# A change to a kernel

A Trainium2 kernel in Tile. Each change is traced through the code before it is run; then its result is given, and at the end why.

## The inputs

From the reference program:

~~~python
D_MODEL = 2048
BATCH = 1
SEQ = 128
DEPTH = 1
DEC_BATCH = 1
DEC_SEQ = 512
PAST_LEN = 256
GRID_W = 64
N_HEADS_A = 8
HEAD_K = 128
HEAD_V = 128
WIDTH_A = N_HEADS_A * HEAD_V
N_GROUPS_B = 8
GROUP_C = 128
WIDTH_B = N_GROUPS_B * GROUP_C
MIX_WIDTH = WIDTH_A + WIDTH_B
SGU_CHUNK = 128
DELTA_CHUNK = 64
SHORT_CONV = 5
FFN_CONV = 3
D_FF = 5632
N_MOD = 6
EPS = 1e-6
QK_WIDTH = N_HEADS_A * HEAD_K
QKV_WIDTH = 2 * QK_WIDTH + WIDTH_A
IN_OFFSETS = (QKV_WIDTH, QKV_WIDTH + WIDTH_A, QKV_WIDTH + WIDTH_A + 2 * N_HEADS_A,
              QKV_WIDTH + WIDTH_A + 4 * N_HEADS_A, QKV_WIDTH + WIDTH_A + 4 * N_HEADS_A + WIDTH_B)
P_IN = QKV_WIDTH + WIDTH_A + 4 * N_HEADS_A + 2 * WIDTH_B
kernel_name = "hybrid_gdn_gmlp_flow_step"
_first_inputs = setup_inputs
_narrow_inputs = setup_inputs
~~~

The reference program's inputs, by name, type and shape:

~~~text
x_prompt: float32 [1, 128, 2048]
x_sample: float32 [1, 512, 2048]
state_fwd: float32 [1, 1, 8, 128, 128]
state_bwd: float32 [1, 1, 8, 128, 128]
c: float32 [1, 2048]
c_ctx: float32 [2048]
w_ada: float32 [1, 2048, 12288]
b_ada: float32 [1, 12288]
norm1_w: float32 [1, 2048]
w_in: float32 [1, 2048, 6176]
conv_a_w: float32 [1, 1, 5, 3072]
a_log: float32 [1, 2, 8]
dt_bias: float32 [1, 2, 8]
gdn_norm_w: float32 [1, 128]
sgu_norm_w: float32 [1, 1024]
sgu_w: float32 [1, 8, 128, 128]
sgu_b: float32 [1, 8, 128]
w_out: float32 [1, 2048, 2048]
norm2_w: float32 [1, 2048]
w_up: float32 [1, 2048, 11264]
ffn_conv_w: float32 [1, 3, 3, 11264]
ffn_conv_b: float32 [1, 11264]
w_down: float32 [1, 5632, 2048]
final_norm_w: float32 [2048]
~~~

## The kernel

This version passes the check below. Parts that the changes do not touch are left out, as marked.

~~~python
from contextlib import ExitStack
import concourse.bass as bass
import concourse.tile as tile
from concourse import mybir
from concourse._compat import with_exitstack
F32 = mybir.dt.float32
F32R = mybir.dt.float32r
AF = mybir.ActivationFunctionType
ALU = mybir.AluOpType
PSUM = bass.MemoryType.PSUM
DRAM = bass.MemoryType.DRAM
D = 2048
KD = 16
TL, TC = 512, 128
T = TL + TC
HALF = 320
H = 8
NF = 44
EPS = 1e-6
CTX_OFF = 516
CONV_LEN = 644
ROWS, GW = 8, 64
LOG = False
class Light:
    def __init__(self, gen, deps=(), lat=0.0):
        self.gen, self.deps, self.lat = gen, deps, lat
        self.ready, self.done = None, None
class Weave:
    def __init__(self):
        self.t = 0.0
        self.lights = []
    def add(self, gen, deps=(), lat=0.0):
        x = Light(gen, deps, lat)
        self.lights.append(x)
        return x
    def _ready(self, x):
        if x.ready is None:
            if any(d.done is None for d in x.deps):
                return None
            x.ready = max([self.t if not x.deps else 0.0] + [d.done for d in x.deps]) + x.lat
        return x.ready
    def _advance(self, x):
        try:
            pe, lat = next(x.gen)
            self.t += pe
            x.ready = self.t + lat
        except StopIteration:
            x.done = self.t
            self.lights.remove(x)
    def poll(self):
        again = True
        while again:
            again = False
            for x in self.lights:
                r = self._ready(x)
                if r is not None and r <= self.t:
                    self._advance(x)
                    again = True
                    break
    def heavy(self, cost):
        self.t += cost
        self.poll()
    def finish(self, *xs):
        t0 = self.t
        while any(x.done is None for x in xs):
            rs = [(self._ready(x), n) for n, x in enumerate(self.lights)]
            r, n = min((r, n) for r, n in rs if r is not None)
            self.t = max(self.t, r)
            self._advance(self.lights[n])
        if LOG and self.t > t0 + 0.5:
            print(f"forced: {t0:.1f} -> {self.t:.1f}")
class Mark:
    def __init__(self, done=None):
        self.done = done
@with_exitstack
def hybrid_step_kernel(ctx: ExitStack, tc: tile.TileContext, i, o):
    nc = tc.nc
    V, S, G, PE, SY = nc.vector, nc.scalar, nc.gpsimd, nc.tensor, nc.sync
    ctx.enter_context(tc.manual_schedule())
    const = ctx.enter_context(tc.tile_pool(name="const", bufs=1))
    actp = ctx.enter_context(tc.tile_pool(name="act", bufs=16))
    wp = ctx.enter_context(tc.tile_pool(name="w", bufs=3))
    dram = ctx.enter_context(tc.tile_pool(name="dram", bufs=1, space=DRAM))
    psA = ctx.enter_context(tc.tile_pool(name="psA", bufs=2, space=PSUM))
    ps1 = ExitStack()
    psG = ps1.enter_context(tc.tile_pool(name="psG", bufs=3, space=PSUM))
    psB = ps1.enter_context(tc.tile_pool(name="psB", bufs=1, space=PSUM))
    wv = Weave()
    def gbank():
        return psG.tile([128, 512], F32, tag="g", name="g")
    def cload(name, shape):
        t = const.tile(shape, F32, name=name)
        SY.dma_start(out=t, in_=i[name])
        return t
    reqs = []
    def want(src, n):
        reqs.append((src, n))
    KP = 512
    for e in range(8):
        want(i["w_sv0"][e], KP)
        if e >= 4:
            want(i["w_h"][e - 4, 0], KP)
    for j in range(4):
        want(i["w_h"][j, 1], KP)
    for m in range(4, 32):
        for hf in range(2):
            want(i["w_h"][m, hf], KP)
    for ci in range(2):
        for pc in range(8):
            want(i["w_sv12"][ci, pc], 272)
    for nm, n in (("w_u", 8), ("w_out", KD)):
        for m in range(n):
            for hf in range(2):
                want(i[nm][m, hf], KP)
    for g in range(NF // 4):
        for n in range(4):
            for m in (2 * (4 * g + n), 2 * (4 * g + n) + 1):
                for hf in range(2):
                    want(i["w_up"][m, hf], KP)
            if n == 0 and g:
                for dp in range(8):
                    want(i["w_down"][g - 1, dp], KP)
    for dp in range(8):
        want(i["w_down"][NF // 4 - 1, dp], KP)
    raws, pieces = {}, {}
    nxt = {"raw": 0, "conv": 0, "use": 0}
    def load_to(r):
        while nxt["raw"] <= min(r, len(reqs) - 1):
            src, n = reqs[nxt["raw"]]
            raw = wp.tile([128, 1024], F32, tag="wraw", name="wraw")
            SY.dma_start(out=raw[:, :2 * n], in_=src)
            raws[nxt["raw"]] = raw
            nxt["raw"] += 1
    def conv_to(p):
        while nxt["conv"] <= min(p, 2 * len(reqs) - 1):
# ... lines 136 to 139 left out
            hi = wp.tile([128, KP], F32R, tag="whi", name="whi", bufs=4)
            lo = wp.tile([128, KP], F32R, tag="wlo", name="wlo", bufs=4)
# ... lines 142 to 147 left out
    def piece():
        p = nxt["use"]
        nxt["use"] += 1
        conv_to(p + 2)
        load_to(p // 2 + 2)
        return pieces.pop(p)
    def new_act(k):
        return (actp.tile([128, T + 2], F32R, tag="ahi", name=f"ahi{k}"),
                actp.tile([128, T + 2], F32R, tag="alo", name=f"alo{k}"))
    def split(src, k):
        hi, lo = new_act(k)
        S.activation(out=hi[:, :T], in_=src, func=AF.Copy)
        V.tensor_tensor(out=lo[:, :T], in0=src, in1=hi[:, :T].bitcast(F32), op=ALU.subtract)
        return hi, lo
    def mm3(outs, wh, wl, xs, first, last, ext=0):
        for n, (a, b) in enumerate(((wl, xs[0]), (wh, xs[1]), (wh, xs[0]))):
            for hh in range(2):
                c = slice(hh * HALF, (hh + 1) * HALF + hh * ext)
                PE.matmul(out=outs[hh], lhsT=a, rhs=b[:, c], start=first and n == 0, stop=last and n == 2)
    def kprod(outs, acts, k0, k1, first, last, ext=0):
        for k in range(k0, k1):
            if k % 4 == 0:
                hi, lo = piece()
            c = slice(k % 4 * 128, (k % 4 + 1) * 128)
            mm3(outs, hi[:, c], lo[:, c], acts[k], first and k == k0, last and k == k1 - 1, ext)
            yield 0.82
    def pa_tile():
        pt = psA.tile([128, 2, 512], F32, tag="pA", name="pA")
        return pt, [pt[:, 0, :HALF], pt[:, 1, :HALF]]
    def proj(acts, k0=0, k1=KD, after=None):
        pt, outs = pa_tile()
        for k, c in enumerate(kprod(outs, acts, k0, k1, True, True), k0):
            wv.heavy(c)
            if after is not None:
                after(k)
        return pt
    c_pad = cload("c_pad", [128, KD, 32])
    S.activation(out=c_pad, in_=c_pad, func=AF.Silu)
    mods = const.tile([128, 6, KD, 2], F32, name="mods")
    scm = const.tile([128, 2, KD, 2], F32, name="scm")
    CH = [[(0, 2 * e), (0, 2 * e + 1), (1, 2 * e), (1, 2 * e + 1)] for e in range(8)]
# ... lines 189 to 193 left out
    cs = {}
    def ada_load_to(p, pool, last):
        while acur["n"] <= min(p, last):
            n = acur["n"]
            w = pool.tile([128, 2, 512], F32, tag="wada", name="wada")
            SY.dma_start(out=w, in_=i["w_ada"][n // 8, n % 8].rearrange("p (a b) -> p a b", a=2))
            aw[n] = w
            acur["n"] += 1
    def ada_piece(pa, ch, pc):
        w = aw.pop(ch * 8 + pc)
        for a in range(2):
            k = pc * 2 + a
            r = 32 * (k % 4)
            PE.matmul(out=pa[r:r + 32, :], lhsT=c_pad[:, k, :], rhs=w[:, a, :],
                      start=k < 4, stop=k >= 12, skip_group_check=True)
    def ada_finish(pa, ch, pool):
        asb = pool.tile([128, 512], F32, tag="asb", name="asb")
        S.activation(out=asb, in_=pa, func=AF.Copy)
        def rest():
# ... lines 213 to 216 left out
            am = pool.tile([128, 4, 2], F32, tag="am", name="am")
# ... lines 218 to 233 left out
    def ada_light(ch0, ch1, pool, spool, gap):
        for ch in range(ch0, ch1):
            pa = psB.tile([128, 512], F32, tag="pa", name="pa")
            for pc in range(8):
                ada_load_to(ch * 8 + pc + 1, pool, ch1 * 8 - 1)
                ada_piece(pa, ch, pc)
                yield 0.43, gap
            rest = ada_finish(pa, ch, spool)
            yield 0.0, 1.5
            rest()
            yield 0.43, gap
    def bcast_row(cols, get):
        a, b = get(), get()
        for c in range(5):
            PE.matmul(out=a[:, c * 128:(c + 1) * 128] if c < 4 else b[:, :128],
                      lhsT=cols[:, c:c + 1].to_broadcast([128, 128]), rhs=cs["ident"],
                      start=True, stop=True)
        return a, b
    def col_sums(acc, get):
        ps = get()
        for c in range(5):
            PE.matmul(out=ps[:, c:c + 1], lhsT=acc[:, c * 128:(c + 1) * 128], rhs=cs["ones"][:, 0:1],
                      start=True, stop=True)
        return ps
    def rsqrt5(ps, scale, eps, pool):
        r = pool.tile([128, 5], F32, tag="rs", name="rs")
        V.tensor_scalar(out=r, in0=ps[:, 0:5], scalar1=scale, scalar2=eps, op0=ALU.mult, op1=ALU.add)
        r2 = pool.tile([128, 5], F32, tag="rs2", name="rs2")
        G.tensor_tensor(out=r2, in0=r, in1=cs["mhalf"][:, 0:5], op=ALU.pow)
        return r2
    def sumsq(acc, src, first, pool, tag="sq"):
        if first:
            S.activation(out=acc, in_=src, func=AF.Square)
        else:
            sq = pool.tile([128, T], F32, tag=tag, name="sq")
            S.activation(out=sq, in_=src, func=AF.Square)
            V.tensor_tensor(out=acc, in0=acc, in1=sq, op=ALU.add)
    svss = const.tile([128, 5, 3], F32, name="svss")
    def sv_outs(n, get):
        a0, _ = pa_tile()
        a1, _ = pa_tile()
        g = get()
        return [a0[:, 0, :n], a0[:, 1, :n], a1[:, 0, :n], a1[:, 1, :n], g[:, :n]]
    def sv_k(outs, k, acts, wts, n):
        hi, lo = wts
        for t in range(5):
            tk = slice(t * 128, (t + 1) * 128)
            xh, xl = acts[k][0][:, tk], acts[k][1][:, tk]
            PE.matmul(out=outs[t], lhsT=xh, rhs=lo, start=k == 0, stop=False)
            PE.matmul(out=outs[t], lhsT=xh, rhs=hi, start=False, stop=False)
            PE.matmul(out=outs[t], lhsT=xl, rhs=hi, start=False, stop=k == KD - 1)
            yield 3 * n / 2400.0
    def sv_finish(outs, ci, col0, n, skip, get):
        for t in range(5):
            g = get()[:, :n]
            S.activation(out=g, in_=outs[t][:, skip:skip + n], func=AF.Gelu_apprx_tanh)
            G.dma_start(out=svd[:, t, col0:col0 + n], in_=g)
            S.activation(out=outs[t][:, skip:skip + n], in_=g, func=AF.Square, accum_out=svss[:, t, ci:ci + 1])
    mixd = dram.tile([KD, 128, T], F32, name="mixd")
    svd = dram.tile([128, 5, 1024], F32, name="svd")
    gcd = dram.tile([80, 128], F32, name="gcd")
    pard = dram.tile([4, 128, 2, HALF], F32, name="pard")
    lbd = dram.tile([2, 128, 160], F32, name="lbd")
    abr = const.tile([128, 5, 32], F32, name="abr")
    hs = []
    with tc.tile_pool(name="start", bufs=1) as sp, tc.tile_pool(name="start2", bufs=2) as sp2, \
            tc.tile_pool(name="start7", bufs=6) as sp7:
        xs, xq = [], []
        for q in range(4):
            t = sp.tile([128, 4, T], F32, name=f"xq{q}")
            SY.dma_start(out=t, in_=i["xT"][:, q * 4:(q + 1) * 4, :])
            xq.append(t)
        cs["ident"] = cload("ident", [128, 128])
        ada_load_to(4, sp7, 63)
        for nm, sh in (("b_ada", [128, 6, KD]), ("n1w", [128, KD])):
            cs[nm] = cload(nm, sh)
        load_to(0)
        for nm, v, n in (("ones", 1.0, 128), ("half", 0.5, 8), ("mhalf", -0.5, 8)):
            cs[nm] = const.tile([128, n], F32, name=nm)
            V.memset(cs[nm], v)
        for nm, sh in (("dmask", [128, 2, 128]), ("n2w", [128, KD]), ("a_log", [128, 16]),
                       ("dt_bias", [128, 16]), ("i16", [128, 16]), ("rmask", [128, 2]), ("lv", [128, 32]),
                       ("nl32", [128, 32]), ("i32", [128, 32]), ("conv_a", [128, 24, 5]),
                       ("gdn_w", [128, 1]), ("sgu_nw", [128, 8])):
            cs[nm] = cload(nm, sh)
        acc = sp.tile([128, T], F32, name="acc")
        for q in range(4):
            for a in range(4):
                xs.append(xq[q][:, a, :])
                sumsq(acc, xq[q][:, a, :], q + a == 0, sp2)
        pa0 = psB.tile([128, 512], F32, tag="pa", name="pa")
        for pc in range(2):
            ada_load_to(pc + 4, sp7, 63)
            ada_piece(pa0, 0, pc)
        r2 = rsqrt5(col_sums(acc, gbank), 1.0 / D, EPS, sp)
        bc = bcast_row(r2, gbank)
        bcs = sp.tile([128, T], F32, name="bcs")
        V.tensor_copy(out=bcs[:, :TL], in_=bc[0])
        V.tensor_copy(out=bcs[:, TL:], in_=bc[1][:, :TC])
        for k in range(2):
            V.tensor_tensor(out=xs[k], in0=xs[k], in1=bcs, op=ALU.mult)
        def modulate_k(k):
            x = xs[k]
            if k > 1:
                V.tensor_tensor(out=x, in0=x, in1=bcs, op=ALU.mult)
            for seg, r in ((slice(0, TL), 0), (slice(TL, T), 1)):
                V.tensor_scalar(out=x[:, seg], in0=x[:, seg], scalar1=scm[:, 0, k, r:r + 1],
                                scalar2=mods[:, 0, k, r:r + 1], op0=ALU.mult, op1=ALU.add)
            hs.append(split(x, k))
        pend = []
        outs = None
        def half_tile(j):
            pt, po = pa_half()
            for _ in kprod(po, hs, 0, 8, True, True):
                yield
            par = wp.tile([128, 1024], F32, tag="wraw", name="par")[:, 0:T].rearrange("p (a b) -> p a b", a=2)
            for hh in range(2):
                S.activation(out=par[:, hh, :], in_=pt[hh][:, :HALF], func=AF.Copy)
            G.dma_start(out=pard[j], in_=par)
        def pa_half():
            pt = [gbank(), gbank()]
            return pt, [p[:, :HALF] for p in pt]
        gq = []
        def g0():
            gq.append(0)
            return xq[3].rearrange("p a b -> p (a b)")[:, 480 * len(gq) - 480:480 * len(gq)]
        def sv_stage(e):
            for a in range(2):
                wts = piece()
                for _ in sv_k(outs, 2 * e + a, hs, wts, KP):
                    yield
            if e == 7:
                for t in range(5):
                    V.tensor_copy(out=abr[:, t, :], in_=outs[t][:, 0:32])
                sv_finish(outs, 0, 0, 480, 32, g0)
            if e >= 4:
                yield from half_tile(e - 4)
        def work(n):
            for _ in range(n):
                while pend:
                    if next(pend[0], 1) is None:
                        break
                    pend.pop(0)
        for e in range(8):
            pa = psB.tile([128, 512], F32, tag="pa", name="pa") if e else pa0
            for pc in range(8):
                if e or pc > 1:
                    ada_load_to(e * 8 + pc + 4, sp7, 63)
                    ada_piece(pa, e, pc)
                if pc == 3 and e:
                    if outs is None:
                        outs = sv_outs(KP, gbank)
                    pend.append(sv_stage(e - 1))
                work(3)
            rest = ada_finish(pa, e, sp2)
# ... lines 389 to 397 left out
    for nm in ("gc", "neg", "es", "egl", "beta"):
        gate[nm] = const.tile([128, 5, 2, H], F32, name=nm)
    dmask = cs["dmask"]
    def gates(gp):
        tri = hp.tile([128, 10, 128], F32, tag="DT", name="tri")[:, 0:4, :]
        G.dma_start(out=tri, in_=i["tri"])
        alog, dtb = cs["a_log"], cs["dt_bias"]
        yield 0.0, 0.0
        a = gp.tile([128, 5, 16], F32, name="a")
        V.tensor_tensor(out=a, in0=abr[:, :, 0:16], in1=dtb.unsqueeze(1).to_broadcast([128, 5, 16]),
                        op=ALU.add)
        e = gp.tile([128, 5, 16], F32, name="e")
        S.activation(out=e, in_=a, func=AF.Abs)
        S.activation(out=e, in_=e, func=AF.Exp, scale=-1.0)
        z = gp.tile([128, 5, 16], F32, name="z")
        V.tensor_scalar(out=z, in0=e, scalar1=2.0, scalar2=None, op0=ALU.add)
        V.reciprocal(out=z, in_=z)
        V.tensor_tensor(out=z, in0=z, in1=e, op=ALU.mult)
        z2 = gp.tile([128, 5, 16], F32, name="z2")
        V.tensor_tensor(out=z2, in0=z, in1=z, op=ALU.mult)
        p = gp.tile([128, 5, 16], F32, name="p")
        V.tensor_scalar(out=p, in0=z2, scalar1=1.0 / 17, scalar2=None, op0=ALU.mult)
        for n in (15, 13, 11, 9, 7, 5, 3):
            V.scalar_tensor_tensor(out=p, in0=p, scalar=1.0 / n, in1=z2, op0=ALU.add, op1=ALU.mult)
        V.scalar_tensor_tensor(out=p, in0=p, scalar=1.0, in1=z, op0=ALU.add, op1=ALU.mult)
        V.tensor_scalar(out=a, in0=a, scalar1=0.0, scalar2=None, op0=ALU.max)
        V.scalar_tensor_tensor(out=a, in0=p, scalar=2.0, in1=a, op0=ALU.mult, op1=ALU.add)
        S.activation(out=alog, in_=alog, func=AF.Exp)
        gl = gp.tile([128, 5, 2, H], F32, name="gl")
        V.scalar_tensor_tensor(out=gl.rearrange("p c d h -> p c (d h)"), in0=a, scalar=-1.0,
                               in1=alog.unsqueeze(1).to_broadcast([128, 5, 16]),
                               op0=ALU.mult, op1=ALU.mult)
        b = gate["beta"].rearrange("p c d h -> p c (d h)")
        S.activation(out=b, in_=abr[:, :, 16:32], func=AF.Exp, scale=-1.0)
        V.tensor_scalar(out=b, in0=b, scalar1=1.0, scalar2=None, op0=ALU.add)
        V.reciprocal(out=b, in_=b)
# ... lines 434 to 440 left out
        V.tensor_copy(out=gate["gc"], in_=pv[0])
        ghc = gp.tile([128, H, 5, 2], F32, name="ghc")
        for d in range(2):
            V.tensor_copy(out=ghc[:, :, :, d], in_=gate["gc"][:, :, d, :].rearrange("p c h -> p h c"))
        S.activation(out=gate["neg"], in_=pv[0], func=AF.Exp)
        V.tensor_scalar(out=gate["neg"], in0=gate["neg"], scalar1=-1.0, scalar2=None, op0=ALU.mult)
        S.activation(out=gate["es"], in_=pv[1], func=AF.Exp)
        S.activation(out=gate["egl"], in_=pv[2], func=AF.Exp)
        yield 1.1, 2.5
        pt = gbank()
        PE.transpose(out=pt[:80, :128], in_=ghc.rearrange("p h c d -> p (h c d)"), identity=cs["ident"])
        gr = hp.tile([128, 128], F32, tag="sqk", name="gr")[:80, :]
        V.tensor_copy(out=gr, in_=pt[:80, :128])
        G.dma_start(out=gcd, in_=gr)
        yield 0.1, 0.0
    hd = ExitStack()
    hp = hd.enter_context(tc.tile_pool(name="hd", bufs=1))
    hp2 = hd.enter_context(tc.tile_pool(name="hd2", bufs=2))
    i16, rmask, lv, nl32, i32 = (cs[n] for n in ("i16", "rmask", "lv", "nl32", "i32"))
    cw, gw, snw = cs["conv_a"], cs["gdn_w"], cs["sgu_nw"]
    pads = []
    for n in range(2):
        pd = hp.tile([128, 648], F32, name=f"pad{n}")
        G.memset(pd, 0.0)
        pads.append(pd)
    UF = hp.tile([128, 10, 128], F32, name="UF")
    G.memset(UF, 0.0)
    T64 = hp.tile([128, 5, 64], F32, name="T64")
    G.memset(T64, 0.0)
    npad = [0]
    def off(c):
        return c * 128 if c < 4 else CTX_OFF
    def blk(b):
        return slice(32 * b, 32 * b + 32)
    pairs = (((0, 1), (2, 3)), ((1, 0), (3, 2)))
    halves = (slice(0, 64), slice(64, 128))
    segs = ((slice(2, 2 + HALF), 0, slice(0, HALF)), (slice(2 + HALF, 2 + TL), 1, slice(0, TL - HALF)),
            (slice(6 + TL, 6 + T), 1, slice(TL - HALF, HALF)))
    def conv(pt, idx, dst, part=None):
        pd = pads[npad[0] % 2]
        npad[0] += 1
        for a, hh, b in segs:
            if part is None:
                S.activation(out=pd[:, a], in_=pt[:, hh, b], func=AF.Copy)
            else:
                V.tensor_tensor(out=pd[:, a], in0=pt[:, hh, b], in1=part[:, hh, b], op=ALU.add)
        yield 0.0, 1.0
        V.tensor_scalar(out=dst, in0=pd[:, 0:CONV_LEN], scalar1=cw[:, idx, 0:1], scalar2=None, op0=ALU.mult)
        for tp in range(1, 5):
            V.scalar_tensor_tensor(out=dst, in0=pd[:, tp:tp + CONV_LEN], scalar=cw[:, idx, tp:tp + 1],
                                   in1=dst, op0=ALU.mult, op1=ALU.add)
            yield 0.0, 0.8
        S.activation(out=dst, in_=dst, func=AF.Silu)
    dload = {}
    def delta_load(h):
        S0 = hp.tile([128, 2, 128], F32, tag="S0", name="S0")
        G.dma_start(out=S0, in_=i["states"][:, h].rearrange("d p e -> p d e"))
        R = hp.tile([128, 10, 128], F32, tag="R", name="R")
        G.dma_start(out=R, in_=gcd[10 * h:10 * h + 10, :].rearrange("u t -> (u t)").unsqueeze(0)
                    .to_broadcast([128, 1280]).rearrange("p (u t) -> p u t", u=10))
        dload[h] = (S0, R)
    def delta(h, KQ, Vt, sg, vfree, tails):
# ... lines 503 to 505 left out
        Kt = hp.tile([128, 5, 128], F32, tag="Kt", name="Kt")
        Vn = hp.tile([128, 5, 128], F32, tag="Vn", name="Vn")
        pk, pc = gbank(), gbank()
# ... lines 509 to 511 left out
        V.tensor_copy(out=Kt[:, 0:4, :], in_=pk.rearrange("p (c t) -> p c t", c=4))
        V.tensor_copy(out=Kt[:, 4, :], in_=pc[:, 0:128])
# ... lines 514 to 517 left out
        vfree.done = wv.t
        ssk = hp.tile([128, 5], F32, tag="ssk", name="ssk")
        sqk = hp.tile([128, 128], F32, tag="sqk", name="sqk")
        for c in range(5):
            S.activation(out=sqk, in_=Kt[:, c, :], func=AF.Square, accum_out=ssk[:, c:c + 1])
        DT = hp.tile([128, 10, 128], F32, tag="DT", name="DT")
# ... lines 524 to 528 left out
        S.activation(out=DT, in_=DT, func=AF.Exp)
        S.activation(out=R[:, 0:8, :], in_=R[:, 0:8, :], func=AF.Exp)
        V.tensor_scalar(out=ssk, in0=ssk, scalar1=EPS, scalar2=None, op0=ALU.add)
        nk = hp.tile([128, 5], F32, tag="nk", name="nk")
        G.tensor_tensor(out=nk, in0=ssk, in1=cs["half"][:, 0:5], op=ALU.pow)
        rk = hp.tile([128, 5], F32, tag="rk", name="rk")
        V.reciprocal(out=rk, in_=ssk)
        rb = hp.tile([128, 5, 2], F32, tag="rb", name="rb")
        V.tensor_tensor(out=rb, in0=beh, in1=rk.unsqueeze(2).to_broadcast([128, 5, 2]), op=ALU.mult)
        rbs = hp.tile([128, 5, 2], F32, tag="rbs", name="rbs")
        V.tensor_tensor(out=rbs, in0=rb, in1=esh, op=ALU.mult)
# ... lines 540 to 542 left out
        LT = hp.tile([128, 10, 128], F32, tag="LT", name="LT")
# ... lines 544 to 559 left out
        Ls = hp.tile([128, 10, 32], F32, tag="s1", name="Ls")
# ... lines 561 to 563 left out
        V.tensor_tensor(out=Ls, in0=Ls, in1=i32.unsqueeze(1).to_broadcast([128, 10, 32]), op=ALU.add)
        Ll = hp.tile([128, 10, 32], F32, tag="s3", name="Ll")
        V.transpose(out=Ll[:, 0::2, :], in_=Ls[:, 0::2, :])
        S.activation(out=Ll[:, 1::2, :], in_=Ls[:, 1::2, :], func=AF.Copy)
# ... lines 568 to 570 left out
        S.activation(out=KQ[:, 1, :], in_=KQ[:, 1, :], func=AF.Square)
        Lr = hp.tile([128, 10, 32], F32, tag="s2", name="Lr")
        V.transpose(out=Lr, in_=Ll)
# ... lines 574 to 577 left out
        scan = hp.tile([128, 20, 128], F32, tag="scan", name="scan")
# ... lines 579 to 584 left out
        W16 = hp.tile([128, 10, 16], F32, tag="W16", name="W16")
        tm = hp.tile([128, 10, 16], F32, tag="tm", name="tm")
        V.tensor_copy(out=W16, in_=i16.unsqueeze(1).to_broadcast([128, 10, 16]))
# ... lines 588 to 592 left out
        W = hp.tile([128, 10, 32], F32, tag="W", name="W")
        V.tensor_scalar(out=W[:, :, 0:16], in0=W16, scalar1=rmask[:, 0:1], scalar2=None, op0=ALU.mult)
        V.tensor_scalar(out=W[:, :, 16:32], in0=W16, scalar1=rmask[:, 1:2], scalar2=None, op0=ALU.mult)
        X = hp.tile([128, 10, 32], F32, tag="X", name="X")
        V.transpose(out=X, in_=W)
        yield 0.0, 1.0
        def quads(a, b):
            ps = gbank()
            p3 = ps[:, 0:320].rearrange("p (u t) -> p u t", u=10)
            for u in range(10):
                for q in range(4):
                    PE.matmul(out=p3[blk(q), u, :], lhsT=a[blk(q), u, :], rhs=b[blk(q), u, :],
                              start=True, stop=True)
            return p3
        p3 = quads(Lr, X)
        P = hp.tile([128, 10, 32], F32, tag="s1", name="P")
        V.tensor_tensor(out=P, in0=p3, in1=lv.unsqueeze(1).to_broadcast([128, 10, 32]), op=ALU.mult)
        yield 1.5, 0.9
        p3 = quads(W, P)
        Tt = hp.tile([128, 10, 32], F32, tag="s2", name="Tt")
        Uu = hp.tile([128, 10, 32], F32, tag="s3", name="Uu")
        V.tensor_tensor(out=Tt[:, 0::2, :], in0=X[:, 0::2, :], in1=p3[:, 0::2, :], op=ALU.add)
        V.tensor_tensor(out=Uu[:, 1::2, :], in0=X[:, 1::2, :], in1=p3[:, 1::2, :], op=ALU.add)
        V.transpose(out=Tt[:, 1::2, :], in_=Uu[:, 1::2, :])
        V.transpose(out=Uu[:, 0::2, :], in_=Tt[:, 0::2, :])
# ... lines 618 to 625 left out
        Q = hp.tile([128, 5, 32], F32, tag="Q", name="Q")
        V.tensor_copy(out=Q, in_=p3)
# ... lines 628 to 658 left out
        Q6 = hp.tile([128, 5, 64], F32, tag="Q6", name="Q6")
        V.tensor_copy(out=Q6, in_=p3)
# ... lines 661 to 667 left out
        S.mul(out=UF[halves[0], 0::2, halves[1]], in_=p3[halves[0]], mul=-1.0)
        V.tensor_scalar(out=UF[halves[1], 1::2, halves[0]], in0=p3[halves[1]], scalar1=-1.0,
                        scalar2=None, op0=ALU.mult)
        yield 1.1, 0.5
        nst = hp.tile([128, 2, 128], F32, tag="nst", name="nst")
        sts = {0: S0[:, 0, :], 7: S0[:, 1, :]}
        for s in range(5):
            cd = [(s, 0), (3 - s, 1)] if s < 4 else [(4, 0), (4, 1)]
            pss, rr, vds = [], [], []
            for c, d in cd:
                ps = gbank()
                pss.append(ps)
                if s < 4:
                    PE.matmul(out=ps[:, 0:128], lhsT=KQ[:, 0, off(c):off(c) + 128], rhs=sts[2 * c + d],
                              start=True, stop=True)
                    r = hp.tile([128, 128], F32, tag=f"r{d}", name="r")
# ... lines 684 to 690 left out
            for n, (c, d) in enumerate(cd):
                PE.matmul(out=pss[n][:, 128:256], lhsT=UF[:, 2 * c + d, :], rhs=rr[n], start=True, stop=True)
                if s != 3:
                    vd = hp.tile([128, 128], F32, tag=f"vd{d}", name="vd")
# ... lines 695 to 702 left out
            for n, (c, d) in enumerate(cd):
                PE.matmul(out=pss[n][:, 256:384], lhsT=Kt[:, c, :], rhs=vds[n], start=True, stop=True)
                if s < 4:
                    u2 = 2 * (c + 1 if d == 0 else c - 1) + d
                    sts[u2] = scan[:, u2, :]
                    V.scalar_tensor_tensor(out=sts[u2], in0=sts[2 * c + d], scalar=eglh[:, c, d:d + 1],
                                           in1=pss[n][:, 256:384], op0=ALU.mult, op1=ALU.add)
                else:
                    V.tensor_copy(out=nst[:, d, :], in_=pss[n][:, 256:384])
            yield 0.43, 0.6
        G.dma_start(out=o["states"][:, h].rearrange("d p e -> p d e"), in_=nst)
        po, pc = gbank(), gbank()
        for c in range(5):
            oo = po[:, c * 128:(c + 1) * 128] if c < 4 else pc[:, 0:128]
            mms = [(scan[:, 8 + 2 * c + d, :], DT[:, 2 * c + d, :]) for d in range(2)]
            if c < 4:
                mms += [(sts[2 * c + d], R[:, 2 * c + d, :]) for d in range(2)]
            for n, (a, b) in enumerate(mms):
                PE.matmul(out=oo, lhsT=a, rhs=b, start=n == 0, stop=n == len(mms) - 1)
        if h + 1 < H:
            delta_load(h + 1)
        tails.append(wv.add(delta_tail(h, KQ, sg, scan, po, pc), lat=0.3))
        yield 3.9, 0.0
    def delta_tail(h, KQ, sg, scan, po, pc):
        y = scan[:, 0:5, :].rearrange("p a b -> p (a b)")
        for seg, pp in ((slice(0, TL), po), (slice(TL, T), pc[:, 0:TC])):
            S.activation(out=y[:, seg], in_=pp, func=AF.Square)
            V.scalar_tensor_tensor(out=sg[:, seg], in0=pp, scalar=gw, in1=sg[:, seg],
                                   op0=ALU.mult, op1=ALU.mult)
        for seg, o0 in ((slice(0, TL), 0), (slice(TL, T), CTX_OFF)):
            V.scalar_tensor_tensor(out=y[:, seg], in0=KQ[:, 1, o0:o0 + seg.stop - seg.start],
                                   scalar=128.0 * 128.0 * EPS, in1=y[:, seg], op0=ALU.mult, op1=ALU.add)
        yield 0.0, 2.6
        ps = col_sums(y, gbank)
        f = rsqrt5(ps, 1.0 / 128, 128.0 * EPS * EPS, hp)
        yield 1.1, 2.6
        b0, b1 = bcast_row(f, gbank)
        V.tensor_tensor(out=sg[:, :TL], in0=sg[:, :TL], in1=b0, op=ALU.mult)
        V.tensor_tensor(out=sg[:, TL:], in0=sg[:, TL:], in1=b1[:, :TC], op=ALU.mult)
        G.dma_start(out=mixd[h], in_=sg)
        yield 1.1, 0.0
    gpool = hd.enter_context(tc.tile_pool(name="gates", bufs=1))
    lg = wv.add(gates(gpool), [Mark(0.0)], 4.0)
    wv.poll()
    deltas, vfree, tails = [], [], []
    for h in range(H):
        if h > 1:
            wv.finish(deltas[h - 2])
            wv.finish(tails[h - 2])
        KQ = hp2.tile([128, 2, CONV_LEN], F32, tag="KQ", name="KQ")
        Vt = hp.tile([128, CONV_LEN], F32, tag="V", name="V")
        sg = hp2.tile([128, T], F32, tag="sg", name="sg")
        cl = []
        for j, dst in enumerate((KQ[:, 1, :], KQ[:, 0, :], Vt, None)):
            part = None
            if h == 0:
                part = hp.tile([128, 10, 128], F32, tag="LT", name="part").rearrange("p a b -> p (a b)")
                part = part[:, 0:T].rearrange("p (a b) -> p a b", a=2)
                G.dma_start(out=part, in_=pard[j])
            pt = proj(hs, 0 if h else 8)
            if h == 0 and j == 0:
                la = wv.add(ada_light(8, 20, hp2, hp, 5.6))
            if j < 3:
                cl.append(wv.add(conv(pt, 3 * h + j, dst, part), cl[-1:] + (vfree[-1:] if j == 2 else [])))
                wv.poll()
            else:
                src = pt[:, :, :HALF]
                if part is not None:
                    V.tensor_tensor(out=part, in0=src, in1=part, op=ALU.add)
                    src = part
                S.activation(out=sg.rearrange("p (a b) -> p a b", a=2), in_=src, func=AF.Silu)
        deps = cl + [lg] + deltas[-1:]
        vfree.append(Mark())
        if h == 0:
            wv.finish(lg)
            delta_load(0)
        deltas.append(wv.add(delta(h, KQ, Vt, sg, vfree[-1], tails), deps, 0.0))
        if LOG:
            print(f"head {h} projected at {wv.t:.1f}", [d.done and round(d.done) for d in deltas])
    def g1():
        return hp2.tile([128, 272], F32, tag="svt", name="svt")
    for ci in (1, 2):
        outs = sv_outs(272, gbank)
        for k in range(KD):
            wts = piece()
            for c in sv_k(outs, k, hs, wts, 272):
                wv.heavy(c)
        sv_finish(outs, ci, 480 + 272 * (ci - 1), 272, 0, g1)
    rsv = hp.tile([128, 5], F32, name="rsv")
    def sv_norm():
        yield 0.0, 3.0
        rs = hp.tile([128, 5], F32, name="rs_sv")
        V.tensor_reduce(out=rs, in_=svss, axis=mybir.AxisListType.X, op=ALU.add)
        V.tensor_scalar(out=rs, in0=rs, scalar1=1.0 / 1024, scalar2=EPS, op0=ALU.mult, op1=ALU.add)
        G.tensor_tensor(out=rsv, in0=rs, in1=cs["mhalf"][:, 0:5], op=ALU.pow)
        yield 0.0, 1.5
    ln = wv.add(sv_norm())
    def sgu(g, pt):
        ug = hp2.tile([128, T], F32, tag="sg", name="ug")
        S.activation(out=ug.rearrange("p (a b) -> p a b", a=2), in_=pt[:, :, :HALF], func=AF.Gelu_apprx_tanh)
        sv = hp.tile([128, CONV_LEN], F32, tag="V", name="sv")[:, 0:T].rearrange("p (t c) -> p t c", t=5)
        SY.dma_start(out=sv, in_=svd[:, :, g * 128:(g + 1) * 128])
        wb = hp2.tile([128, 2, 128], F32, tag="sgwb", name="sgwb")
        SY.dma_start(out=wb, in_=i["sgu_wb"][:, g])
        yield 0.0, 4.0
        V.tensor_tensor(out=sv, in0=sv, in1=rsv.unsqueeze(2).to_broadcast([128, 5, 128]), op=ALU.mult)
# ... lines 809 to 814 left out
        V.scalar_tensor_tensor(out=mt[:, 0:4, :], in0=pa.rearrange("p (t i) -> p t i", t=4),
                               scalar=snw[:, g:g + 1],
                               in1=wb[:, 1, :].unsqueeze(1).to_broadcast([128, 4, 128]),
                               op0=ALU.mult, op1=ALU.add)
# ... lines 819 to 823 left out
    def mix_load():
        for pool, tag, n in ((hp2, "KQ", 2), (hp2, "KQ", 2), (hp, "scan", 4), (hp, "LT", 2), (hp, "DT", 2),
                             (hp, "R", 2), (hp, "Kt", 1), (hp, "Vn", 1)):
            if tag == "KQ":
                t = pool.tile([128, 2, CONV_LEN], F32, tag=tag, name="mixh")[:, :, 0:T]
            else:
                t = pool.tile([128, 5 * n, 128], F32, tag=tag, name="mixh")
                t = t.rearrange("p (a b) c -> p a (b c)", a=n)
            holds.extend(t[:, a, :] for a in range(n))
        for k in range(8):
            (SY if k < 6 else G).dma_start(out=holds[k], in_=mixd[k])
        yield 0.0, 0.0
    ms = []
    def mix_split(k):
        if k < 14:
            ms.append(split(holds[k], k))
# ... lines 840 to 848 left out
    def mix_last(k):
        if k == 14:
            wv.finish(sgs[7])
            ms.append(split(holds[15], 15))
    pt0 = proj(ms, after=mix_last)
    hd.close()
    x1p = ctx.enter_context(tc.tile_pool(name="x1", bufs=1))
    fp = ctx.enter_context(tc.tile_pool(name="ff", bufs=1))
    fp2 = ctx.enter_context(tc.tile_pool(name="ff2", bufs=2))
    x1, h2 = [], []
    fcw = fp.tile([128, 2 * NF, 9], F32, name="fcw")
    SY.dma_start(out=fcw, in_=i["ffn_w"])
    fcb = fp.tile([128, 2 * NF], F32, name="fcb")
    SY.dma_start(out=fcb, in_=i["ffn_b"])
    NP = (ROWS + 2) * (GW + 2)
    fpads = []
    for n in range(2):
        pd = fp.tile([128, NP + TC + 2], F32, name=f"fpad{n}")
        G.memset(pd, 0.0)
        fpads.append(pd)
    def residual(pt, k, m):
        x = x1[k]
        for seg, hh, b, r in ((slice(0, HALF), 0, slice(0, HALF), 0),
                              (slice(HALF, TL), 1, slice(0, TL - HALF), 0),
                              (slice(TL, T), 1, slice(TL - HALF, HALF), 1)):
            V.scalar_tensor_tensor(out=x[:, seg], in0=pt[:, hh, b], scalar=mods[:, m, k, r:r + 1],
                                   in1=x[:, seg], op0=ALU.mult, op1=ALU.add)
    def h2_split(k):
        hi, lo = new_act(k)
        for seg, r in ((slice(0, TL), 0), (slice(TL, T), 1)):
            sc = scm[:, 1, k, r:r + 1]
            S.activation(out=hi[:, seg], in_=x1[k][:, seg], func=AF.Copy, scale=sc)
            V.scalar_tensor_tensor(out=lo[:, seg], in0=x1[k][:, seg], scalar=sc,
                                   in1=hi[:, seg].bitcast(F32), op0=ALU.mult, op1=ALU.subtract)
        V.tensor_copy(out=hi[:, T:], in_=mods[:, 3, k, :])
        V.tensor_tensor(out=lo[:, T:], in0=mods[:, 3, k, :], in1=hi[:, T:].bitcast(F32), op=ALU.subtract)
        h2.append((hi, lo))
    with tc.tile_pool(name="ada2", bufs=2) as ap2, tc.tile_pool(name="ada1", bufs=1) as ap1:
        la = wv.add(ada_light(20, 24, ap2, ap1, 4.4))
        acc = fp.tile([128, T], F32, tag="bcs", name="acc")
        for k in range(KD):
            x = x1p.tile([128, T], F32, name=f"x1_{k}")
# ... lines 891 to 904 left out
    def norm2():
        yield 0.0, 10.0
        r2 = rsqrt5(col_sums(acc, gbank), 1.0 / D, EPS, fp)
        yield 0.6, 2.6
        bc = bcast_row(r2, gbank)
        bcs = fp.tile([128, T], F32, tag="bcs", name="bcs")
        S.activation(out=bcs[:, :TL], in_=bc[0], func=AF.Copy)
        S.activation(out=bcs[:, TL:], in_=bc[1][:, :TC], func=AF.Copy)
        bcss.append(bcs)
        yield 1.1, 0.0
    ln2 = wv.add(norm2())
    with tc.tile_pool(name="gg", bufs=5) as ggp:
        def up(m, tag):
            pt, _ = pa_tile()
            for c in kprod([pt[:, 0, :HALF], pt[:, 1, :HALF + 2]], h2, 0, KD, True, True, 2):
                wv.heavy(c)
            acc = fp2.tile([128, T], F32, tag=tag, name=tag)
            return acc, wv.add(upconv(m, pt, acc), [ln2])
        def upconv(m, pt, acc):
# ... lines 924 to 927 left out
            wsh = fp2.tile([128, 2], F32, tag="wsh", name="wsh")
# ... lines 929 to 958 left out
        def gate_mul(gt, vl, hi, lo):
            S.activation(out=gt, in_=gt, func=AF.Silu)
            yield 0.0, 0.8
            V.tensor_tensor(out=vl, in0=gt, in1=vl, op=ALU.mult)
            S.activation(out=hi, in_=vl, func=AF.Copy)
            yield 0.0, 0.8
            V.tensor_tensor(out=lo, in0=vl, in1=hi.bitcast(F32), op=ALU.subtract)
        def gated(n):
            gt, l1 = up(2 * n, "gt")
            vl, l2 = up(2 * n + 1, "vl")
            hi = ggp.tile([128, T], F32R, tag="ghi", name="ghi")
            lo = ggp.tile([128, T], F32R, tag="glo", name="glo")
            return (hi, lo), wv.add(gate_mul(gt, vl, hi, lo), [l1, l2], 0.0)
        def down(g, gs, ls):
            def part(d, q0, q1):
                (hi, lo), pt = ws[d], pts[d]
                for q in range(q0, q1):
                    c = slice(q * 128, (q + 1) * 128)
                    mm3([pt[:, 0, :HALF], pt[:, 1, :HALF]], hi[:, c], lo[:, c], gs[q], q == 0, q == 3)
                    wv.heavy(0.82)
            ws, pts = {}, {}
            early = 2 if g == NF // 4 - 1 else 0
            wv.finish(*ls[:3])
            for d in range(KD):
                if d not in ws:
                    for e in range(d, max(d + 1, early)):
                        ws[e] = piece()
                        pts[e] = psD.tile([128, 2, 512], F32, tag="d", name="d")
                        part(e, 0, 3)
                    wv.finish(*ls)
                part(d, 3, 4)
                pt = pts[d]
                residual(pt, d, 5)
                if g == NF // 4 - 1:
                    sumsq(facc, x1[d], d == 0, fp2, "vl")
                    S.activation(out=x1[d], in_=x1[d], func=AF.Copy, scale=fnw[:, d:d + 1])
        prev = None
        for g in range(NF // 4):
            cur = []
            for n in range(4):
                cur.append(gated(4 * g + n))
                if g == 0 and n == 0:
                    wv.finish(ln2)
                    ps1.close()
                    psD = ctx.enter_context(tc.tile_pool(name="psD", bufs=2, space=PSUM))
                if n == 0 and prev is not None:
                    down(g - 1, [x[0] for x in prev], [x[1] for x in prev])
            prev = cur
        wv.finish(*[x[1] for x in prev[:3]])
        facc = fp.tile([128, T], F32, tag="bcs", name="facc")
        fnw = fp.tile([128, KD], F32, name="fnw")
        SY.dma_start(out=fnw, in_=i["fnw"])
        down(NF // 4 - 1, [x[0] for x in prev], [x[1] for x in prev])
        pt, _ = pa_tile()
        r2 = rsqrt5(col_sums(facc, lambda: pt[:, 0, :]), 1.0 / D, EPS, fp)
        pt, _ = pa_tile()
        bc = bcast_row(r2, iter([pt[:, 0, :], pt[:, 1, :]]).__next__)
        bcs = fp.tile([128, T], F32, tag="bcs", name="rf")
        S.activation(out=bcs[:, :TL], in_=bc[0], func=AF.Copy)
        V.tensor_copy(out=bcs[:, TL:], in_=bc[1][:, :TC])
        for k in range(KD):
            (G if k % 3 == 1 else V).tensor_tensor(out=x1[k], in0=x1[k], in1=bcs, op=ALU.mult)
            SY.dma_start(out=o["y"][:, k, :], in_=x1[k])
OUTS = {"y": (128, KD, T), "states": (2, H, 128, 128)}
def layout(**x):
    import numpy as np
    x = {k: np.asarray(v) for k, v in x.items()}
    f = np.float32
    A = {}
    xx = np.concatenate([x["x_sample"][0], x["x_prompt"][0]], axis=0)
    A["xT"] = xx.T.reshape(KD, 128, T).transpose(1, 0, 2)
    cp = np.zeros((D, 32), f)
    cp[:, 0] = x["c"][0]
# ... lines 1032 to 1044 left out
    def tiles(w):
        n = w.shape[1] // 128
        return w.reshape(2, 8, 128, n, 128).transpose(3, 0, 2, 1, 4).reshape(n, 2, 128, 1024)
    A["w_h"] = tiles(w[:, :4096]).reshape(4, 8, 2, 128, 1024).transpose(1, 0, 2, 3, 4).reshape(32, 2, 128, 1024)
    A["w_u"] = tiles(w[:, 4128:5152])
    def rows(w):
        return w.reshape(8, 2, 128, w.shape[1]).transpose(0, 2, 1, 3).reshape(8, 128, -1)
# ... lines 1052 to 1063 left out
    u = tiles(x["w_up"][0])
    A["w_up"] = u.reshape(2, NF, 2, 128, 1024).transpose(1, 0, 2, 3, 4).reshape(2 * NF, 2, 128, 1024)
    A["w_down"] = x["w_down"][0].reshape(11, 4, 128, 8, 2, 128).transpose(0, 3, 2, 4, 1, 5).reshape(11, 8, 128, 1024)
    A["ffn_w"] = x["ffn_conv_w"][0].reshape(9, 2, NF, 128).transpose(3, 2, 1, 0).reshape(128, 2 * NF, 9)
    A["ffn_b"] = x["ffn_conv_b"][0].reshape(2, NF, 128).transpose(2, 1, 0).reshape(128, 2 * NF)
    n = np.arange(128)
    A["ident"] = np.eye(128)
    s = np.zeros((128, 2))
    for g in range(4):
        s[32 * g, 0] = s[32 * g + 1, 1] = 1
    A["sel"] = s
    j, t = n[:, None], n[None, :]
    A["tri"] = np.stack([j <= t, j >= t, j > t, j < t], axis=1)
    A["dmask"] = np.stack([np.where(j <= t, 0.0, -1e30), np.where(j >= t, 0.0, -1e30)], axis=1)
    A["i16"] = (n[:, None] % 16 == np.arange(16)[None, :])
    r = n % 32
    A["rmask"] = np.stack([r < 16, r >= 16], axis=1)
    A["i32"] = r[:, None] == np.arange(32)[None, :]
    A["nl32"] = A["i32"] - 1.0
    A["lv"] = (r[:, None] >= 16) & (np.arange(32)[None, :] < 16)
    return {k: np.ascontiguousarray(v, dtype=f) for k, v in A.items()}
def kernel(**inputs):
    import numpy as np
    import concourse.bacc as bacc
    from concourse.bass_utils import run_bass_kernel_spmd
    arrays = layout(**inputs)
    nc = bacc.Bacc("TRN2", target_bir_lowering=False, num_devices=1)
    ins = {k: nc.dram_tensor(f"in_{k}", v.shape, F32, kind="ExternalInput").ap() for k, v in arrays.items()}
    outs = {k: nc.dram_tensor(f"out_{k}", s, F32, kind="ExternalOutput").ap() for k, s in OUTS.items()}
    with tile.TileContext(nc) as tc:
        hybrid_step_kernel(tc, ins, outs)
    r = run_bass_kernel_spmd(nc, [{f"in_{k}": v for k, v in arrays.items()}], core_ids=[0]).results[0]
    y = r["out_y"].transpose(2, 1, 0).reshape(T, D)
    st = r["out_states"]
    return y[None, TL:], y[None, :TL], st[None, None, 0], st[None, None, 1]
~~~

## The check

Each version is built for the chip and then run in the instruction-level simulator with its race detector on. The run must end, and the outputs must be finite and agree with the reference within bounds. A version can fail by a data race, a semaphore race, a deadlock, NaN or inf, wrong values, a read of memory that it has not written, or a refusal by the build. The simulator fills memory that was never written with NaN and refuses most reads of bytes that still belong to an earlier tile. Tile gives a tile its slot at its first write; tiles of one tag take their slots in the order in which the code first writes them, while other ready work may be reordered; a deadlock over slots is found when the kernel is built.

## Change 1, to the kernel above

~~~diff
--- before.py
+++ after.py
@@ -20,7 +20,11 @@
 CTX_OFF = 516
 CONV_LEN = 644
 ROWS, GW = 8, 64
+NPAR = 5
 LOG = False
+PACK = (("ident", 128), ("b_ada", 6 * KD), ("n1w", KD), ("n2w", KD), ("fnw", KD), ("dmask", 256), ("a_log", 16),
+        ("dt_bias", 16), ("i16", 16), ("rmask", 2), ("lv", 32), ("nl32", 32), ("i32", 32), ("conv_a", 120),
+        ("gdn_w", 1), ("sgu_nw", 8))
 class Light:
     def __init__(self, gen, deps=(), lat=0.0):
         self.gen, self.deps, self.lat = gen, deps, lat
@@ -98,11 +102,11 @@
     KP = 512
     for e in range(8):
         want(i["w_sv0"][e], KP)
-        if e >= 4:
-            want(i["w_h"][e - 4, 0], KP)
-    for j in range(4):
+        if e >= 3:
+            want(i["w_h"][e - 3, 0], KP)
+    for j in range(NPAR):
         want(i["w_h"][j, 1], KP)
-    for m in range(4, 32):
+    for m in range(NPAR, 32):
         for hf in range(2):
             want(i["w_h"][m, hf], KP)
     for ci in range(2):
@@ -292,7 +296,7 @@
     mixd = dram.tile([KD, 128, T], F32, name="mixd")
     svd = dram.tile([128, 5, 1024], F32, name="svd")
     gcd = dram.tile([80, 128], F32, name="gcd")
-    pard = dram.tile([4, 128, 2, HALF], F32, name="pard")
+    pard = dram.tile([NPAR, 128, 2, HALF], F32, name="pard")
     lbd = dram.tile([2, 128, 160], F32, name="lbd")
     abr = const.tile([128, 5, 32], F32, name="abr")
     hs = []
@@ -303,19 +307,19 @@
             t = sp.tile([128, 4, T], F32, name=f"xq{q}")
             SY.dma_start(out=t, in_=i["xT"][:, q * 4:(q + 1) * 4, :])
             xq.append(t)
-        cs["ident"] = cload("ident", [128, 128])
+        pk = const.tile([128, sum(n for _, n in PACK)], F32, name="pk")
+        SY.dma_start(out=pk, in_=i["pk"])
+        o0 = 0
+        for nm, n in PACK:
+            cs[nm] = pk[:, o0:o0 + n]
+            o0 += n
+        for nm, n in (("b_ada", KD), ("conv_a", 5), ("dmask", 128)):
+            cs[nm] = cs[nm].rearrange("p (a b) -> p a b", b=n)
         ada_load_to(4, sp7, 63)
-        for nm, sh in (("b_ada", [128, 6, KD]), ("n1w", [128, KD])):
-            cs[nm] = cload(nm, sh)
         load_to(0)
         for nm, v, n in (("ones", 1.0, 128), ("half", 0.5, 8), ("mhalf", -0.5, 8)):
             cs[nm] = const.tile([128, n], F32, name=nm)
             V.memset(cs[nm], v)
-        for nm, sh in (("dmask", [128, 2, 128]), ("n2w", [128, KD]), ("a_log", [128, 16]),
-                       ("dt_bias", [128, 16]), ("i16", [128, 16]), ("rmask", [128, 2]), ("lv", [128, 32]),
-                       ("nl32", [128, 32]), ("i32", [128, 32]), ("conv_a", [128, 24, 5]),
-                       ("gdn_w", [128, 1]), ("sgu_nw", [128, 8])):
-            cs[nm] = cload(nm, sh)
         acc = sp.tile([128, T], F32, name="acc")
         for q in range(4):
             for a in range(4):
@@ -366,8 +370,8 @@
                 for t in range(5):
                     V.tensor_copy(out=abr[:, t, :], in_=outs[t][:, 0:32])
                 sv_finish(outs, 0, 0, 480, 32, g0)
-            if e >= 4:
-                yield from half_tile(e - 4)
+            if e >= 3:
+                yield from half_tile(e - 3)
         def work(n):
             for _ in range(n):
                 while pend:
@@ -476,7 +480,24 @@
     halves = (slice(0, 64), slice(64, 128))
     segs = ((slice(2, 2 + HALF), 0, slice(0, HALF)), (slice(2 + HALF, 2 + TL), 1, slice(0, TL - HALF)),
             (slice(6 + TL, 6 + T), 1, slice(TL - HALF, HALF)))
-    def conv(pt, idx, dst, part=None):
+    def load_part(j):
+        t = wp.tile([128, 1024], F32, tag="wraw", name="part")[:, 0:T].rearrange("p (a b) -> p a b", a=2)
+        SY.dma_start(out=t, in_=pard[j])
+        return t
+    def out_gate(pt, sg, j):
+        src = pt[:, :, :HALF]
+        if j < NPAR:
+            part = load_part(j)
+            yield 0.0, 3.0
+            V.tensor_tensor(out=part, in0=src, in1=part, op=ALU.add)
+            src = part
+        S.activation(out=sg.rearrange("p (a b) -> p a b", a=2), in_=src, func=AF.Silu)
+        yield 0.0, 0.0
+    def conv(pt, idx, dst, j):
+        part = None
+        if j < NPAR:
+            part = load_part(j)
+            yield 0.0, 3.0
         pd = pads[npad[0] % 2]
         npad[0] += 1
         for a, hh, b in segs:
@@ -721,7 +742,7 @@
                 PE.matmul(out=oo, lhsT=a, rhs=b, start=n == 0, stop=n == len(mms) - 1)
         if h + 1 < H:
             delta_load(h + 1)
-        tails.append(wv.add(delta_tail(h, KQ, sg, scan, po, pc), lat=0.3))
+        tails.append(wv.add(delta_tail(h, KQ, sg, scan, po, pc)))
         yield 3.9, 0.0
     def delta_tail(h, KQ, sg, scan, po, pc):
         y = scan[:, 0:5, :].rearrange("p a b -> p (a b)")
@@ -754,29 +775,21 @@
         sg = hp2.tile([128, T], F32, tag="sg", name="sg")
         cl = []
         for j, dst in enumerate((KQ[:, 1, :], KQ[:, 0, :], Vt, None)):
-            part = None
-            if h == 0:
-                part = hp.tile([128, 10, 128], F32, tag="LT", name="part").rearrange("p a b -> p (a b)")
-                part = part[:, 0:T].rearrange("p (a b) -> p a b", a=2)
-                G.dma_start(out=part, in_=pard[j])
-            pt = proj(hs, 0 if h else 8)
+            pt = proj(hs, 0 if 4 * h + j >= NPAR else 8)
             if h == 0 and j == 0:
                 la = wv.add(ada_light(8, 20, hp2, hp, 5.6))
             if j < 3:
-                cl.append(wv.add(conv(pt, 3 * h + j, dst, part), cl[-1:] + (vfree[-1:] if j == 2 else [])))
+                cl.append(wv.add(conv(pt, 3 * h + j, dst, 4 * h + j), cl[-1:] + (vfree[-1:] if j == 2 else [])))
                 wv.poll()
             else:
-                src = pt[:, :, :HALF]
-                if part is not None:
-                    V.tensor_tensor(out=part, in0=src, in1=part, op=ALU.add)
-                    src = part
-                S.activation(out=sg.rearrange("p (a b) -> p a b", a=2), in_=src, func=AF.Silu)
+                cl.append(wv.add(out_gate(pt, sg, 4 * h + j)))
+                wv.poll()
         deps = cl + [lg] + deltas[-1:]
         vfree.append(Mark())
         if h == 0:
             wv.finish(lg)
             delta_load(0)
-        deltas.append(wv.add(delta(h, KQ, Vt, sg, vfree[-1], tails), deps, 0.0))
+        deltas.append(wv.add(delta(h, KQ, Vt, sg, vfree[-1], tails), deps, 0.3))
         if LOG:
             print(f"head {h} projected at {wv.t:.1f}", [d.done and round(d.done) for d in deltas])
     def g1():
@@ -1006,8 +1019,7 @@
             prev = cur
         wv.finish(*[x[1] for x in prev[:3]])
         facc = fp.tile([128, T], F32, tag="bcs", name="facc")
-        fnw = fp.tile([128, KD], F32, name="fnw")
-        SY.dma_start(out=fnw, in_=i["fnw"])
+        fnw = cs["fnw"]
         down(NF // 4 - 1, [x[0] for x in prev], [x[1] for x in prev])
         pt, _ = pa_tile()
         r2 = rsqrt5(col_sums(facc, lambda: pt[:, 0, :]), 1.0 / D, EPS, fp)
@@ -1081,6 +1093,7 @@
     A["i32"] = r[:, None] == np.arange(32)[None, :]
     A["nl32"] = A["i32"] - 1.0
     A["lv"] = (r[:, None] >= 16) & (np.arange(32)[None, :] < 16)
+    A["pk"] = np.concatenate([np.asarray(A.pop(nm), dtype=f).reshape(128, n) for nm, n in PACK], axis=1)
     return {k: np.ascontiguousarray(v, dtype=f) for k, v in A.items()}
 def kernel(**inputs):
     import numpy as np
~~~

### Trace

1. Hunks in order.
   - `NPAR = 5` and `PACK` are added.
   - The `want` list moves one half tile earlier and covers five tiles.
   - `pard` becomes `[5,128,2,320]` in DRAM.
   - One const tile `pk` replaces sixteen loads, and `cs[...]` become slices of it.
   - `half_tile` now runs from stage 3.
   - `load_part` takes a `wraw` slot (3 bufs) and loads on SY. `out_gate` is a new light that reads a `pA` tile (2 bufs) and writes `sg`. `conv` loads its own part and yields 3.0.
   - The tail loses lat 0.3 and the delta gains 0.3.
   - The head loop picks k0 by `4 * h + j`.
   - `fnw` comes from `cs`. `layout` builds `pk`.

2. Weight order. Requests for e=0..2 are sv0 only. For e=3..7 they are sv0[e], then w_h[0..4, 0]. Next come w_h[0..4, 1], then both halves from m=5. On the consumer side, stage e takes two sv pieces, and from e=3 `half_tile(e - 3)` takes two more (k=0, 4). The heads use `0 if 4 * h + j >= NPAR else 8`: tiles 0..3 in head 0 and tile 4 in head 1 take two pieces, and tile 5 onward takes four. Both sequences match, and the `w_h` layout index is 4h+j.

3. Does `half_tile(0)` have its activations? It runs after `sv_k(outs, 2 * e + a, hs, ...)` with e=3, which has already indexed hs[6] and hs[7]. `kprod(po, hs, 0, 8, ...)` needs hs[0..7], so all eight exist. A stage now has about 18 yields against 24 slots of `work(3)` per chunk. Banks: `sv_outs` holds one psG slot and `pa_half` takes two, which makes three. `ada_finish` is partly left out, so its bank cannot be read. The new overlap at e=4 has the form of the retained ones at e=5..7.

4. Is `pk` correct? Widths are 128+96+16+16+16+256+16+16+16+2+32+32+32+120+1+8 = 803. The kernel sums the same tuple and `layout` concatenates in the same order, so offsets agree. The views are b_ada 6×16, conv_a 24×5 and dmask 2×128, equal to the removed `cload` shapes. `A.pop` removes the single inputs, and the printed users read `cs`. Some of `layout` is left out, including where several arrays are made. `alog` is exponentiated in place, which changes only its own 16 columns. `pk` is loaded before any reader. In const, padding to 32 bytes gives 3200 before and 3232 after, a growth of 32 bytes; the full space total cannot be formed from the printed lines.

5. Does the delayed `conv` keep a `pA` slot past its reuse? Count k-steps of 0.82 from t=0; head-0 projections take 8 steps each.
   - conv0: added at step 8, where it loads. 3.0 needs 4 steps, so it reads pt0 at 12. 1.0 needs 2 steps (14), then four gaps of 0.8, one step each, so it is done at 18.
   - proj2 starts after step 16 on pt0's slot, already read.
   - conv1: waits for conv0, loads at 18, reads pt1 at 22, done at 28. proj3 starts after step 24, which is fine.
   - conv2: loads at 28 and reads pt2 at 32. proj3's last `heavy` is step 32, and head 1's first matmul into that slot is emitted after that poll.

   The copy lands in the last possible poll. Could other lights push it out? `ada_light` and `gates` only add to `t`, so every later poll sees at least 0.82 more time; the count of 4 steps for 3.0 cannot grow, nor can one step for 0.8. `wv.finish(lg)` can only bring lights forward. The order holds.

6. Onward: `out_gate` for tile 3 loads at 32 and reads pt3 at 36. The next user of that slot begins after 40. Tile 4's conv starts at 40 and reads at 44, and its slot is next wanted after the 16-step projection ending at 56. From tile 5 on, conv reads without the 3.0 wait, and a gate with no deps is ready at once in `wv.poll()`.

7. Can parts clog `wraw`? After an odd piece 2r+1, conversion has covered request r+1 and loading reached r+2, so one raw is live.
   - part0 at step 8 has two free slots.
   - part1 at 18 follows an even piece: two raws are live, and part0 was released at 12.
   - part2 at 28 again finds two raws live and part1 released at 22.
   - part3 at 32 comes after the poll in which conv2 read part2.
   - The raw load at 33 finds a slot, because part2 is read and the older raw was completed at 29.

   No SY load waits on a read that is emitted after it. Slots come from a free pool, so the older raw still half converted at step 28 is not the one needed. `conv_to` is partly left out; this uses only its call bounds.

8. Who writes `pard[j]` before the read? `half_tile` issues `G.dma_start(out=pard[j], in_=par)`, and `load_part` reads it from SY. The Trainium skill's DMA page says queues do not order such a pair and that a completion semaphore does. `pard` is a pool tile, so the dependency is recorded and the wait generated. Index 4 exists because the shape has NPAR rows. The final drain of `pend` is in left-out lines.

9. `out_gate` operands: `in0` is the only PSUM input, `part` is SBUF and fp32. The Trainium skill's PSUM page allows one PSUM tensor input. `sg` is written before the tail reads it because `deps = cl + ...` now holds the gate light. Tag `LT` loses its early user, so no first-write order is broken.

10. Tail and delta swap. When delta(h) ends, delta(h+1) is ready at done+0.3 and the tail at the present t, in `poll` and in `finish` alike. The tail thus reads `po, pc` before the next delta asks for `pk, pc` from three banks. The tail's `col_sums` on `scan` moves from 2.9 to 2.6 while the next delta starts 0.3 later, so the single `scan` slot gains margin.

11. Pads: conv0, conv1 and conv2 use pads 0, 1, 0. Tile 4 uses pad 1 at step 44, after conv2 finished at 38. `fnw` columns stay untouched in const until `down`.

12. Weighing. No fault follows from the printed lines. The riskiest new access is conv2's read of pt2 at step 32, closed by `wv.heavy(c)` polling before head 1's projection begins. Next is the `wraw` sharing, closed by parts read 4 steps after loading. Remaining doubt lies in the left-out lines and the full SBUF total. The forecast is that the version passes.

Verdict before the run: it passes the check (chance of passing: 85 in 100).

### Result

The version passed the check.

## Why change 1 passed

A near version deadlocked:

~~~text
DeadlockException: Deadlock detected!
Tile wada_2712 (needed by I-2713, InstDMACopy from kernel.py::203) is waiting for a slot of tag 'wada' (without tag= or offset=, a tile's tag is its name) of pool 'hd2' (bufs=2); all of that tag's slots are held by wada_2589, wada_2679.
Tile g_2633 (needed by I-2634, InstMatmult from kernel.py::538) is waiting for a slot of tag 'g' (without tag= or offset=, a tile's tag is its name) of pool 'psG' (bufs=3); all of that tag's slots are held by g_2598, g_2599, g_2625.
If the tiles on a line above must be live at the same time, raise bufs= for their tag or give some of them another tag.
  line 1106, in kernel: with tile.TileContext(nc) as tc:
~~~

From that version to this one:

~~~diff
--- before.py
+++ after.py
@@ -743,5 +743,5 @@
         if h + 1 < H:
             delta_load(h + 1)
-        tails.append(wv.add(delta_tail(h, KQ, sg, scan, po, pc), lat=0.3))
+        tails.append(wv.add(delta_tail(h, KQ, sg, scan, po, pc)))
         yield 3.9, 0.0
     def delta_tail(h, KQ, sg, scan, po, pc):
@@ -790,5 +790,5 @@
             wv.finish(lg)
             delta_load(0)
-        deltas.append(wv.add(delta(h, KQ, Vt, sg, vfree[-1], tails), deps, 0.0))
+        deltas.append(wv.add(delta(h, KQ, Vt, sg, vfree[-1], tails), deps, 0.3))
         if LOG:
             print(f"head {h} projected at {wv.t:.1f}", [d.done and round(d.done) for d in deltas])
~~~

`psG` has three banks. The last step of `delta` fills `po` and `pc`, which only `delta_tail` reads. Emitting the next delta first leaves it one bank.

In the near version, the tail had `lat=0.3` and the next delta 0.0. When delta(h) ends in `_advance`, a waiting delta(h+1) is ready at that very t, the tail 0.3 later.

The ids fit. After g_2598 and g_2599 come 18 output matmuls (2600 to 2617), four ids of `delta_load` (to 2621), then `Kt`, `Vn`, `pk` and `pc` (2622 to 2625). Eight ids later, g_2633 waits. No tail instruction fits between. Held are likely `po`, the old `pc` and the new `pc`; line 538 falls in a left-out part of `delta`. The `wada` line is likely a follower.

Now the tail is added without lat and the delta with 0.3, so both `poll` and `finish` pick the tail first. It reads `po` and `pc` before the new delta's banks. The rule comes from `_ready` and the message. The kernel before the change had the near version's latencies; likely only its timing protected it, with no delta(h+1) waiting when delta(h) ended (not run).

On a chip. No chip run of this version is shown, and a pass in the simulator leaves that open.

The trace in hindsight. The forecast was right. Step 10 decided it: "The tail thus reads `po, pc` before the next delta asks for `pk, pc` from three banks." It did not say what the old latencies would do beside the new timing, and step 12 ranks conv2's read of pt2 as riskiest instead. Recounted: 803 columns, 3200 and 3232 bytes, 18 yields against 24, reads at steps 12, 22 and 32. The result settles the SBUF total and, for the simulator, the doubts over `ada_finish`, `conv_to`, the left-out part of `layout` and the drain of `pend`, on which steps 3, 4, 7 and 8 rested in part.

To carry over. When a change shifts the timing of generators that share a small PSUM tag, check at the moment one ends which successor is ready first, and whether the reader of the banks still held is emitted before the next one that needs banks.
